# SBUF staging of the PSUM copies in the FFN up projection, for the two token halves of each weight block

A Trainium2 kernel in Tile, reviewed for correctness before it was run.

## The reference

~~~python
import jax
import jax.numpy as jnp
from jax import lax
import numpy as np
D_MODEL = 1024
BATCH = 1
SEQ = 1024
DEPTH = 2
N_META = 16
NORM_EPS = 1e-6
SSM_D_INNER = 2 * D_MODEL
SSM_HEAD_DIM = 64
SSM_HEADS = SSM_D_INNER // SSM_HEAD_DIM
SSM_GROUPS = 4
SSM_HEADS_PER_GROUP = SSM_HEADS // SSM_GROUPS
SSM_STATE = 128
SSM_CONV = 4
SSM_CHUNK = 256
SSM_CONV_DIM = SSM_D_INNER + 2 * SSM_GROUPS * SSM_STATE
SSM_IN_DIM = SSM_D_INNER + SSM_CONV_DIM + SSM_HEADS
SB_HEAD_DIM = 64
SB_HEADS = D_MODEL // SB_HEAD_DIM
SB_WIDTH = SB_HEADS * SB_HEAD_DIM
SB_Q_BLOCK = 128
D_FF = 256 * ((8 * D_MODEL // 3 + 255) // 256)
FFN_CONV = 3
kernel_name = 'hybrid_ssd_stickbreaking_yoco'
def _rmsnorm(x, g):
    x32 = x.astype(jnp.float32)
    y = x32 * lax.rsqrt(jnp.mean(x32 * x32, axis=-1, keepdims=True) + NORM_EPS)
    return (y * g.astype(jnp.float32)).astype(x.dtype)
def _causal_dwconv(x, w, bias):
    width = w.shape[0]
    L = x.shape[1]
    xp = jnp.pad(x, ((0, 0), (width - 1, 0), (0, 0)))
    y = xp[:, 0:L] * w[0] + bias
    for k in range(1, width):
        y = y + xp[:, k:k + L] * w[k]
    return y
def _ssd_mixer(u, w_in, conv_w, conv_b, dt_bias, a_log, d_skip, gate_g, w_out):
    b, L, _ = u.shape
    G, E, P, N, Q = SSM_GROUPS, SSM_HEADS_PER_GROUP, SSM_HEAD_DIM, SSM_STATE, SSM_CHUNK
    f32 = jnp.float32
    z, xbc, dt_raw = jnp.split(u @ w_in, [SSM_D_INNER, SSM_D_INNER + SSM_CONV_DIM], axis=-1)
    xbc = jax.nn.silu(_causal_dwconv(xbc, conv_w, conv_b))
    xs, b_in, c_in = jnp.split(xbc, [SSM_D_INNER, SSM_D_INNER + G * N], axis=-1)
    dt = jax.nn.softplus(dt_raw.astype(f32) + dt_bias.astype(f32))
    a = -jnp.exp(a_log.astype(f32))
    pf = (-N_META) % Q
    pe = (-(pf + L)) % Q
    nc = (pf + L + pe) // Q
    def to_chunks(t, tail):
        return jnp.pad(t, ((0, 0), (pf, pe), (0, 0))).reshape((b, nc, Q) + tail)
    x_c = to_chunks(xs, (G, E, P)).astype(f32)
    b_c = to_chunks(b_in, (G, N)).astype(f32)
    c_c = to_chunks(c_in, (G, N)).astype(f32)
    dt_c = to_chunks(dt, (G, E))
    xdt = x_c * dt_c[..., None]
    a_cs = jnp.cumsum(jnp.transpose(dt_c * a.reshape(G, E), (0, 3, 4, 1, 2)), axis=-1)
    causal = jnp.tril(jnp.ones((Q, Q), dtype=bool))
    decay_in = jnp.exp(jnp.where(causal, a_cs[..., :, None] - a_cs[..., None, :], -jnp.inf))
    cb = jnp.einsum('bclgn,bcsgn->bgcls', c_c, b_c)
    y_diag = jnp.einsum('bgcls,bgecls,bcsgep->bclgep', cb, decay_in, xdt)
    decay_to_end = jnp.exp(a_cs[..., -1:] - a_cs)
    chunk_states = jnp.einsum('bclgn,bgecl,bclgep->cbgepn', b_c, decay_to_end, xdt)
    chunk_decay = jnp.moveaxis(jnp.exp(a_cs[..., -1]), -1, 0)
    def step(state, inp):
        s_new, d = inp
        return state * d[..., None, None] + s_new, state
    _, prev_states = lax.scan(step, jnp.zeros((b, G, E, P, N), f32), (chunk_states, chunk_decay))
    y_off = jnp.einsum('bclgn,cbgepn,bgecl->bclgep', c_c, prev_states, jnp.exp(a_cs))
    y = (y_diag + y_off).reshape(b, nc * Q, SSM_D_INNER)[:, pf:pf + L]
    y = y + (xs.reshape(b, L, SSM_HEADS, P).astype(f32) * d_skip.astype(f32)[:, None]).reshape(b, L, SSM_D_INNER)
    hg = (y * jax.nn.silu(z.astype(f32))).reshape(b, L, G, SSM_D_INNER // G)
    hg = hg * lax.rsqrt(jnp.mean(hg * hg, axis=-1, keepdims=True) + NORM_EPS)
    hg = hg.reshape(b, L, SSM_D_INNER) * gate_g.astype(f32)
    return hg.astype(u.dtype) @ w_out
def _stick_breaking_attention(q, k, v):
    b, L, H, Dh = q.shape
    lp = -(-L // SB_Q_BLOCK) * SB_Q_BLOCK
    pad = ((0, 0), (0, lp - L), (0, 0), (0, 0))
    q, k, v = jnp.pad(q, pad), jnp.pad(k, pad), jnp.pad(v, pad)
    scale = Dh ** -0.5
    outs = []
    for i in range(lp // SB_Q_BLOCK):
        t0, t1 = i * SB_Q_BLOCK, (i + 1) * SB_Q_BLOCK
        logits = jnp.einsum('bthd,bshd->bhts', q[:, t0:t1], k[:, :t1]).astype(jnp.float32) * scale
        t_idx = t0 + jnp.arange(SB_Q_BLOCK)[:, None]
        s_idx = jnp.arange(t1)[None, :]
        visible = s_idx < t_idx
        log_keep = jnp.where(visible, jax.nn.log_sigmoid(-logits), 0.0)
        later = lax.cumsum(log_keep, axis=3, reverse=True) - log_keep
        log_w = jnp.where(visible, jax.nn.log_sigmoid(logits) + later, -jnp.inf)
        w = jnp.exp(log_w).astype(v.dtype)
        outs.append(jnp.einsum('bhts,bshd->bthd', w, v[:, :t1]))
    return jnp.concatenate(outs, axis=1)[:, :L]
def _conv_ffn(u, w_up, conv_w, conv_b, w_down):
    h = _causal_dwconv(u @ w_up, conv_w, conv_b)
    g, val = jnp.split(h, 2, axis=-1)
    return (jax.nn.silu(g) * val) @ w_down
def setup_inputs(seed: int = 0) -> dict:
    key = jax.random.key(seed)
    ks = jax.random.split(key, 32)
    n_a = DEPTH // 2
    n_b = DEPTH - n_a
    f32 = jnp.float32
    def nrm(k, shape, scale):
        return jax.random.normal(k, shape, f32) * scale
    def gain(k, shape):
        return 1.0 + 0.02 * jax.random.normal(k, shape, f32)
    dt0 = jnp.exp(jax.random.uniform(ks[6], (n_a, SSM_HEADS), f32, np.log(1e-3), np.log(1e-1)))
    dt_bias = dt0 + jnp.log(-jnp.expm1(-dt0))
    return {
        'x': jax.random.normal(ks[0], (BATCH, SEQ, D_MODEL), f32),
        'meta_tokens': nrm(ks[1], (N_META, D_MODEL), 1.0),
        'ssd_norm': gain(ks[2], (n_a, D_MODEL)),
        'ssd_w_in': nrm(ks[3], (n_a, D_MODEL, SSM_IN_DIM), D_MODEL ** -0.5),
        'ssd_conv_w': nrm(ks[4], (n_a, SSM_CONV, SSM_CONV_DIM), SSM_CONV ** -0.5),
        'ssd_conv_b': nrm(ks[5], (n_a, SSM_CONV_DIM), 0.02),
        'ssd_dt_bias': dt_bias,
        'ssd_a_log': jnp.log(jax.random.uniform(ks[7], (n_a, SSM_HEADS), f32, 1.0, 16.0)),
        'ssd_d_skip': jax.random.uniform(ks[8], (n_a, SSM_HEADS), f32, 0.5, 1.5),
        'ssd_gate_norm': gain(ks[9], (n_a, SSM_D_INNER)),
        'ssd_w_out': nrm(ks[10], (n_a, SSM_D_INNER, D_MODEL), SSM_D_INNER ** -0.5),
        'kv_norm': gain(ks[11], (D_MODEL,)),
        'w_kv': nrm(ks[12], (D_MODEL, 2 * SB_WIDTH), D_MODEL ** -0.5),
        'sb_norm': gain(ks[13], (n_b, D_MODEL)),
        'sb_w_q': nrm(ks[14], (n_b, D_MODEL, SB_WIDTH), D_MODEL ** -0.5),
        'sb_w_o': nrm(ks[15], (n_b, SB_WIDTH, D_MODEL), SB_WIDTH ** -0.5),
        'ffn_norm': gain(ks[16], (DEPTH, D_MODEL)),
        'ffn_w_up': nrm(ks[17], (DEPTH, D_MODEL, 2 * D_FF), D_MODEL ** -0.5),
        'ffn_conv_w': nrm(ks[18], (DEPTH, FFN_CONV, 2 * D_FF), FFN_CONV ** -0.5),
        'ffn_conv_b': nrm(ks[19], (DEPTH, 2 * D_FF), 0.02),
        'ffn_w_down': nrm(ks[20], (DEPTH, D_FF, D_MODEL), D_FF ** -0.5),
        'final_norm': gain(ks[21], (D_MODEL,)),
    }
def reference(x, meta_tokens, ssd_norm, ssd_w_in, ssd_conv_w, ssd_conv_b, ssd_dt_bias, ssd_a_log,
              ssd_d_skip, ssd_gate_norm, ssd_w_out, kv_norm, w_kv, sb_norm, sb_w_q, sb_w_o,
              ffn_norm, ffn_w_up, ffn_conv_w, ffn_conv_b, ffn_w_down, final_norm):
    b = x.shape[0]
    n_a = DEPTH // 2
    h = jnp.concatenate([jnp.broadcast_to(meta_tokens[None], (b, N_META, D_MODEL)).astype(x.dtype), x], axis=1)
    L = h.shape[1]
    k_shared = None
    v_shared = None
    for layer in range(DEPTH):
        if layer < n_a:
            h = h + _ssd_mixer(_rmsnorm(h, ssd_norm[layer]), ssd_w_in[layer], ssd_conv_w[layer],
                               ssd_conv_b[layer], ssd_dt_bias[layer], ssd_a_log[layer],
                               ssd_d_skip[layer], ssd_gate_norm[layer], ssd_w_out[layer])
        else:
            if layer == n_a:
                kv = _rmsnorm(h, kv_norm) @ w_kv
                k_shared, v_shared = jnp.split(kv.reshape(b, L, 2, SB_HEADS, SB_HEAD_DIM), 2, axis=2)
                k_shared, v_shared = k_shared[:, :, 0], v_shared[:, :, 0]
            j = layer - n_a
            q = (_rmsnorm(h, sb_norm[j]) @ sb_w_q[j]).reshape(b, L, SB_HEADS, SB_HEAD_DIM)
            o = _stick_breaking_attention(q, k_shared, v_shared).reshape(b, L, SB_WIDTH)
            h = h + o @ sb_w_o[j]
        h = h + _conv_ffn(_rmsnorm(h, ffn_norm[layer]), ffn_w_up[layer], ffn_conv_w[layer],
                          ffn_conv_b[layer], ffn_w_down[layer])
    return _rmsnorm(h, final_norm)[:, N_META:]
_drawn_inputs = setup_inputs
def setup_inputs(seed=0):
    import zlib
    import numpy as np
    out = dict(_drawn_inputs(seed))
    spreads = {}
    factors = {'ssd_gate_norm': 3.409,
     'kv_norm': 6.223,
     'sb_norm': 8.0,
     'ffn_norm': 3.678,
     'ffn_conv_b': 3.706,
     'final_norm': 2.754}
    for name, (base, spread) in spreads.items():
        noise = np.random.default_rng([zlib.crc32(name.encode()), seed]).standard_normal(out[name].shape)
        drawn = base * np.exp(spread * noise) if base else spread * noise
        out[name] = jnp.asarray(drawn.astype(out[name].dtype))
    for name, factor in factors.items():
        out[name] = (out[name] * factor).astype(out[name].dtype)
    return out
~~~

## The kernel before

This version passed the check below.

Parts that the change does not touch are left out, as marked.

~~~python
from contextlib import ExitStack
from itertools import chain, cycle
import concourse.bass as bass
import concourse.tile as tile
from concourse import mybir
from concourse._compat import with_exitstack
F32 = mybir.dt.float32
F32R = mybir.dt.float32r
AF = mybir.ActivationFunctionType
ALU = mybir.AluOpType
P = 128
D = 1024
KD = D // P
META = 16
SEQ = 1024
L = META + SEQ
EPS = 1e-6
CB = 116
CH = [(c * CB, min(CB, L - c * CB)) for c in range(9)]
TT = [(0, 348), (348, 348), (696, 344)]
TW = 352
QW = 1056
HALO = 4
NQ = 28
NFT = 12
FNS = (260, 256)
HB = 2
FW = 264
ORG = META - HB
GROUPS = 4
GH = 8
HEADS = GROUPS * GH
DI = 2048
ST = 128
FF = 2816
KF = FF // P
PAIRS = 8
SMB, LGB = 3, 2
DT0 = 0
LAG = 2
EARLY = 2
PACE = (2, 2, 2, 2, 1, 2, 2, 2, 1), (2, 2, 2, 2, 2, 2, 8, 5, 5), (2, 2, 2, 2, 2, 2, 8, 5, 5), (2, 2, 2, 2, 2, 2, 3, 3, 3)
NW = 8
SUMS = ((6, 1), (3, 6), (7, 6), (3, 5), (5, 7)), ((4, 7), (2, 1))
ORD = ((0, 0), (1, 0), (0, 1), (1, 1), (0, 2), (1, 2))
XC = [(c * P, min(P, L - c * P)) for c in range(9)]
XG = [(0, 3 * P), (3 * P, 3 * P), (6 * P, L - 6 * P)]
XB, SQD = 9, (1, 4, 7)
SCALE = 0.125
_PAR = {}
# ... lines 51 to 58 left out
NPAR = _n
class Trunk:
    def __init__(self, ctx, tc, a):
        self.tc, self.nc, self.a = tc, tc.nc, a
        nc = self.nc
        self.cp = ctx.enter_context(tc.tile_pool(name="cp", bufs=1))
        self.qp = ctx.enter_context(tc.tile_pool(name="qp", bufs=NQ))
        self.tmps = ctx.enter_context(tc.tile_pool(name="up", bufs=8))
        self.wp = ctx.enter_context(tc.tile_pool(name="wp", bufs=3))
        self.sp = ctx.enter_context(tc.tile_pool(name="sp", bufs=SMB, space=bass.MemoryType.PSUM))
        self.dp = ctx.enter_context(tc.tile_pool(name="dp", bufs=1, space=bass.MemoryType.DRAM))
# ... lines 70 to 76 left out
    def Q(self, s, dt=F32):
        return self.qp.tile([P, QW], dt, tag="Q", name=self.nm(s))
    def tmp(self, s):
        return self.tmps.tile([P, TW], F32, tag="U", name=self.nm(s))
    def mm(self, s="mm"):
        return self.lp.tile([P, 512], F32, tag="mm", name=self.nm(s), bufs=2)
    def sm(self, s="sm"):
        return self.sp.tile([P, 512], F32, tag="sm", name=self.nm(s))
    def lg(self, s="lg"):
        return self.lp.tile([P, 512], F32, tag="lg", name=self.nm(s), bufs=LGB)
    def banks(self):
        return self.tc.tile_pool(name=self.nm("lp"), bufs=1, space=bass.MemoryType.PSUM)
    def ex(self, s="ex"):
        return self.sp.tile([P, 512], F32, tag="ex", name=self.nm(s), bufs=1)
    def small(self, s):
        return self.cp.tile([P, 4], F32, tag=s, name=self.nm(s), bufs=4)
# ... lines 93 to 95 left out
    def consts(self):
        nc, cp = self.nc, self.cp
        self.params = cp.tile([P, NPAR], F32, tag="params", name="params")
        nc.gpsimd.dma_start(self.params, self.a["params"])
        self.ident = cp.tile([P, P], F32, tag="ident", name="ident")
# ... lines 101 to 103 left out
        self.fold = cp.tile([P, HEADS], F32, tag="fold", name="fold")
# ... lines 105 to 107 left out
        self.one = cp.tile([P, 1], F32, tag="one", name="one")
        nc.vector.memset(self.one, 1.0)
        self.ones = cp.tile([P, P], F32, tag="ones", name="ones")
        nc.vector.memset(self.ones, 1.0)
        self.eps = cp.tile([P, 1], F32, tag="eps", name="eps")
        nc.vector.memset(self.eps, EPS)
        self.less_gain = cp.tile([P, 2 * KD], F32, tag="less_gain", name="less_gain")
        nc.vector.tensor_scalar(self.less_gain, self.par("ffn_norm0", 0, 2 * KD), -1.0, None, op0=ALU.mult)
        self.zero = cp.tile([P, HALO], F32, tag="zero", name="zero")
        nc.vector.memset(self.zero, 0.0)
        self.past = cp.tile([P, CB], F32, tag="past", name="past")
# ... lines 119 to 121 left out
    def load_w(self, src, n, gain=None, pool=None, tags=("wh", "wl")):
        nc = self.nc
        pool = pool or self.wp
        w32 = self.wp.tile([P, 1024], F32, tag="w32", name=self.nm("w32"))
        nc.sync.dma_start(w32[:, :n], src)
        if gain is not None:
            v = w32[:, :n].rearrange("p (k c) -> p k c", k=KD)
            g = gain.unsqueeze(2).to_broadcast([P, KD, n // KD])
            nc.gpsimd.tensor_tensor(v, v, g, op=ALU.mult)
        wh = pool.tile([P, 1024], F32R, tag=tags[0], name=self.nm("wh"))
        wl = pool.tile([P, 1024], F32R, tag=tags[1], name=self.nm("wl"))
# ... lines 133 to 199 left out
    def norm(self, h, j, u):
        s0, n = TT[j]
        if u is None:
            u = [(self.Q("uh", F32R), self.Q("ul", F32R)) for _ in range(KD)] + [self.rp.tile([P, QW], F32, tag="r", name=self.nm("r"))]
# ... lines 204 to 244 left out
    def load_x(self, pool, mx):
        nc, a = self.nc, self.a
        H = HEADS
        ss = self.cp.tile([P, 9], F32, tag="ss0", name="ss0")
        nc.vector.memset(ss, 1.0)
        wdt = self.wp.tile([P, 1024], F32, tag="w32", name="wdt")
        self.ln_exp()
        d = self.dp.tile([KD, P, L], F32, tag="h0_d", name="h0_d")
        r9 = mx.tile([P, 3, 3], F32, tag="r9", name="r9")
        rx = mx.tile([P, 9], F32, tag="rx", name="rx")
        dt = []
        xs = []
        for c, (t0, n) in enumerate(XC):
            xt = pool.tile([P, D], F32, tag="x", name=self.nm("x"), bufs=XB)
# ... lines 259 to 278 left out
        def stream(j):
            g0, gn = XG[j]
            s0, nn = TT[j]
            for c in range(3 * j, 3 * j + 3):
                n = XC[c][1]
                t = self.wp.tile([P, D], F32, tag="wl", name=self.nm("junk"))
# ... lines 285 to 317 left out
        rd = self.dp.tile([9, P], F32, tag="r_d", name="r_d")
# ... lines 319 to 339 left out
    def dt_path(self, parts, r9, cp):
        nc, a = self.nc, self.a
        H, C = HEADS, 9 * HEADS
        heads = cp.tile([P, 2, H], F32, tag="heads", name="heads")
# ... lines 344 to 347 left out
        G = 3 * H
# ... lines 349 to 353 left out
        self.cols = cp.tile([P, 3, 9, H], F32, tag="cols", name="cols")
        R = slice(0, CB), slice(0, C)
# ... lines 356 to 384 left out
        self.cd = cp.tile([P, 9, H], F32, tag="cd", name="cd")
# ... lines 386 to 389 left out
        self.acs_d = self.dp.tile([9, H, CB], F32, tag="acs_d", name="acs_d")
        self.ea_d = self.dp.tile([9, H, CB], F32, tag="ea_d", name="ea_d")
# ... lines 392 to 411 left out
    def in_group(self, u, g, out, pool):
        def block(col, cv, i):
            row = []
            src, tile = self.in_block(u, col, cv, row)
            def first(w, j):
                if j == 0:
                    out[i] = pool.tile([P, L], F32, tag="row", name=self.nm("row"), bufs=1) if i == 4 and g % 2 == 0 else self.Q("xbc")
                    row.append(out[i])
                tile(w, j)
            return src, first
        return [block(2 * DI + g * P, 16 + g, 4), block(2 * DI + (GROUPS + g) * P, 20 + g, 5)] + [
            block(DI + (4 * g + q) * P, 4 * g + q, q) for q in range(4)]
    def gate_group(self, u, g, x, acc, later):
        nc = self.nc
        tt = nc.vector.tensor_tensor
        def block(q):
            def tile(w, j):
                s0, n = TT[j]
# ... lines 430 to 448 left out
            return self.a["w_in"][4 * g + q], tile
        return [block(q) for q in range(4)]
    def gate_norm(self, g, x, acc, j):
        s0, n = TT[j]
# ... lines 453 to 505 left out
    def ssd_decays(self, g, ct, c, pool):
# ... lines 507 to 510 left out
        dk = pool.tile([P, GH * CB], F32, tag="D", name=self.nm("D"))
# ... lines 512 to 515 left out
        if c:
            ce = pool.tile([P, GH * CB], F32, tag="E", name=self.nm("E"), bufs=2)
# ... lines 518 to 528 left out
    def ssd_front(self, g, x, bt, ct, c, dk, pool):
# ... lines 530 to 541 left out
        cbm = pool.tile([P, CB], F32, tag="cbm", name=self.nm("cbm"), bufs=2)
        tt(cbm[:n, :n], pcb[:n, :n], self.past[:n, :n], op=ALU.mult)
        xdt = pool.tile([P, GH, 64], F32, tag="xdt", name=self.nm("xdt"), bufs=2)
# ... lines 545 to 547 left out
        if c < 8:
            pb = self.sm("pb")
            nc.tensor.transpose(pb[:n, :P], bt[:, t0:e], self.ident)
            bk = pool.tile([P, P], F32, tag="bk", name=self.nm("bk"), bufs=2)
            nc.scalar.activation(bk[:n], pb[:n, :P], AF.Copy)
            xde = pool.tile([P, GH, 64], F32, tag="xde", name=self.nm("xde"), bufs=2)
            tt(xde[:n], xdt[:n], self.cols[:n, 2, cc, h0 : h0 + GH].unsqueeze(2).to_broadcast([n, GH, 64]), op=ALU.mult)
        return xdt, xde, bk
    def ssd_back(self, g, x, c, dk, ce, xdt, xde, bk, state, pool):
# ... lines 557 to 562 left out
        if c < 8:
            ps = self.lg("S")
            nc.tensor.matmul(ps, bk[:n], xde[:n].rearrange("p h d -> p (h d)"), start=True, stop=True)
            new = pool.tile([P, GH, 64], F32, tag="state", name=self.nm("state"), bufs=2)
# ... lines 567 to 583 left out
    def mixer(self, mx):
        with self.tc.tile_pool(name="start", bufs=3) as pool:
            hd, u, *dt = self.load_x(pool, mx)
            dt = self.dt_path(*dt, mx)
        with self.tc.tile_pool(name="ssd", bufs=3) as pool:
# ... lines 589 to 597 left out
            def gate(g):
# ... lines 599 to 602 left out
                def spill(q):
                    if q == 0:
                        yd[g] = self.dp.tile([4, P, L], F32, tag=f"y{g}_d", name=f"y{g}_d")
# ... lines 606 to 634 left out
            E = mybir.EngineType
# ... lines 636 to 693 left out
    def last_weights(self, src, pool):
        out = []
        for i in range(KD // 2):
            w32 = self.wp.tile([P, 1024], F32, tag="w32", name=self.nm("w32"))
            self.nc.sync.dma_start(w32.rearrange("p (r c) -> p r c", r=4), src[:, :, 2 * P * i : 2 * P * (i + 1)].rearrange("r p c -> p r c"))
            if i == 2:
                wh, wl = (self.wp.tile([P, 1024], F32R, tag=t, name=self.nm(t)) for t in ("wh", "wl"))
# ... lines 701 to 707 left out
    def enter_ffn(self, layer, h, last, w0, pool):
        nc, F = self.nc, FNS[layer]
        r = self.rp.tile([P, QW], F32, tag="r", name=self.nm("r"))
        edges = [0] + [HB + F * j for j in range(1, 5)]
        if layer == 0:
            edges[0] = HB
            nc.gpsimd.tensor_copy(r[:, :HB], self.zero[:, :HB])
        tiles = [(x, y - x) for x, y in zip(edges, edges[1:])]
        d = self.dp.tile([KD, P, 4 * F], F32, tag=f"hm{layer}", name=f"hm{layer}")
        banks = cycle((self.mm, self.lg, self.ex, self.mm, self.lg))
        ms = {}
        def quarter(j, work=iter(()), pulls=()):
            ws, ops, off = last[j // 2]
            i0 = 4 - len(ops)
            o, n = tiles[j]
            ms[j] = self.sm("ms")
            group = (KD, 2, 1, 1)[j]
            for f in range(KD):
                self.accumulate(h, f, o, n, lambda i, f: tuple(w[:, i0 + i] for w in ws[f]), ops, off, next(banks))
                q = self.tmp("sq")[:, :n]
                nc.scalar.activation(q, h[f][:, o : o + n], AF.Square)
                if f % group:
                    nc.vector.tensor_tensor(total, total, q, op=ALU.add)
                else:
                    total = q
                if f % group == group - 1:
                    nc.tensor.matmul(ms[j][:, :n], self.ones, total, start=f < group, stop=f == KD - 1, skip_group_check=True)
                for _ in range(pulls[f] if pulls else 0):
                    next(work, None)
            factors(j)
            store(j)
        def factors(j):
            o, n = tiles[j]
            c = r[:, o : o + n]
            b, ps = self.tmp("y")[:, :n], ms.pop(j)[:, :n]
            if j == 0:
                self.ln_exp()
            nc.scalar.activation(c, ps, AF.Ln, scale=1.0 / D, bias=self.eps)
            nc.scalar.activation(c, c, AF.Exp, scale=-0.5)
            nc.scalar.activation(b, c, AF.Square, scale=(0.5 / D) ** 0.5)
            stt = nc.vector.scalar_tensor_tensor
            stt(b, ps, EPS * D, b, op0=ALU.add, op1=ALU.mult)
            stt(c, b, 1.5, c, op0=ALU.subtract, op1=ALU.mult)
        def rest():
            forms.append(form_tiles())
            yield from self.forms(h, r, 1, layer, forms[1][1:], pool)
        def form_tiles():
            wide = [(self.Q("bh", F32R), self.Q("bl", F32R)) for _ in range(KD // 4)]
            for x in wide[1]:
                nc.gpsimd.memset(x.bitcast(F32)[:, HB + 2 * F : 2 * FW], 0.0)
            own = {i: (self.Q("bh", F32R), self.Q("bl", F32R)) for i in (0, 2, 3, 4, 6)}
            out = {i: [tuple(x[:, k * FW : k * FW + HB + F] for x in own[i]) for k in range(KD // 2)] for i in own}
            both = [tuple(x[:, k % 2 * 2 * FW : k % 2 * 2 * FW + HB + 2 * F] for x in wide[k // 2]) for k in range(KD // 2)]
            out[1] = [tuple(x[:, : HB + F] for x in hl) for hl in both]
            out[5] = [tuple(x[:, F :] for x in hl) for hl in both]
            two = lambda x, q: x[:, 2 * q * FW : 2 * (q + 1) * FW].rearrange("p (k c) -> p k c", k=2)[:, :, : HB + F]
            pairs = {i: [tuple(two(x, q) for x in own[i]) for q in range(KD // 4)] for i in (2, 3, 4, 6)}
            return out, out, both, pairs
        def store(j):
            for k in range(KD):
                nc.sync.dma_start(d[k, :, F * j : F * (j + 1)], h[k][:, HB + F * j : HB + F * (j + 1)])
        forms = [form_tiles()]
        w0 = self.up_weights(layer, 0, pool, w0)
        quarter(0)
        work = chain(self.forms(h, r, 0, layer, forms[0][1:], pool), self.scaled_tile(h, r, 2, layer))
        for j, pulls in ((1, (0, 0, 1, 1, 1, 1, 1, 1)), (2, (1, 1, 2, 2, 1, 2, 1, 2)), (3, (2,) * KD)):
            quarter(j, work, pulls)
        for _ in work:
            pass
        return d, w0, forms, rest()
    def scaled_tile(self, h, r, j, layer):
        F = FNS[layer]
        c = slice(F * j + HB * (j > 0), F * (j + 1) + HB)
        for k in range(KD):
            self.nc.vector.scalar_tensor_tensor(h[k][:, c], h[k][:, c], self.less_gain[:, KD * layer + k : KD * layer + k + 1], r[:, c], op0=ALU.mult, op1=ALU.mult)
            yield
    def ft(self, pool, s="ft"):
        return pool.tile([P, 2 * FW], F32, tag="ft", name=self.nm(s), bufs=NFT // 2)
    def forms(self, h, r, t, layer, tiles, pool):
        nc, F = self.nc, FNS[layer]
        N, N2 = HB + F, HB + 2 * F
        tt = nc.vector.tensor_tensor
        out, both, pairs = tiles
        s = slice(2 * F * t, 2 * F * t + N2)
        half = range(KD // 2)
        def parts(hl, x):
            nc.scalar.activation(hl[0], x, AF.Copy)
            tt(hl[1], x, hl[0].bitcast(F32), op=ALU.subtract)
        wide = {}
        def less(i, k, x, y):
            if k % 2 == 0:
                wide[i, k // 2] = self.ft(pool).rearrange("p (k c) -> p k c", k=2)[:, :, :N]
            z = wide[i, k // 2][:, k % 2]
            tt(z, x, y, op=ALU.subtract)
            return z
        def both_parts(i, q):
            parts(pairs[i][q], wide[i, q])
        b1, b2 = ([h[k + x][:, s] for k in half] for x in (0, KD // 2))
        b11, b12, b21, b22 = ([x[:, c] for x in b] for b in (b1, b2) for c in (slice(0, N), slice(F, N2)))
        t1, t2, t3, t4 = ({} for _ in range(4))
        if t == 0:
            scaled = self.scaled_tile(h, r, 0, layer)
            for k in half:
                next(scaled)
                parts(out[0][k], b11[k])
                yield
            for k in half:
                next(scaled)
                parts([x[:, :N] for x in both[k]], b21[k])
                yield
        else:
            for k in half:
                parts(out[0][k], b11[k])
                yield
        scaled = self.scaled_tile(h, r, 2 * t + 1, layer)
        for k in half:
            next(scaled)
            t1[k] = less(3, k, b12[k], b11[k])
            yield
        for k in half:
            next(scaled)
            t2[k] = less(2, k, b22[k], t1[k])
            if k % 2:
                both_parts(2, k // 2)
            yield
        for k in half:
            if k % 2 == 0:
                both_parts(3, k // 2)
            t3[k] = less(4, k, b22[k], b12[k])
            yield
        for k in half:
            c = slice(0 if t else N, N2)
            parts([x[:, c] for x in both[k]], b2[k][:, c])
            t4[k] = less(6, k, b21[k], t2[k])
            if k % 2:
                yield
        for i in (4, 6):
            for q in range(KD // 4):
                both_parts(i, q)
                yield
    def up_parts(self, t, n, own, b, pool):
        p, tags = (pool, ("fh", "fl")) if own else (self.wp, ("wh", "wl"))
        hi, lo = (p.tile([P, 1024], F32R, tag=tag, name=self.nm(tag)) for tag in tags)
        self.nc.scalar.activation(hi[:, :n], t, AF.Copy)
        (self.nc.vector if b < 2 else self.nc.gpsimd).tensor_tensor(lo[:, :n], t, hi[:, :n].bitcast(F32), op=ALU.subtract)
        return hi, lo
    def up_raw(self, layer, b):
        out = [self.wp.tile([P, 1024], F32, tag="w32", name=self.nm("w32")) for _ in range(2)]
        for t, i in zip(out, (b, KF + b)):
            self.nc.sync.dma_start(t, self.a["w_up"][layer, i])
        return out
    def up_sums(self, b, g, v, pool):
        H = D // 2
        tt = (self.nc.vector if b < 2 else self.nc.gpsimd).tensor_tensor
        x, y = (pool.tile([P, QW], F32, tag="x32", name=self.nm("x32"), bufs=2) for _ in range(2))
        tt(x[:, :H], v[:, :H], v[:, H:], op=ALU.add)
        tt(x[:, H:D], x[:, :H], g[:, :H], op=ALU.subtract)
        f2 = self.up_parts(x[:, :D], D, True, b, pool)
        tt(y[:, :H], g[:, :H], v[:, :H], op=ALU.subtract)
        tt(y[:, H:D], g[:, H:], x[:, H:D], op=ALU.subtract)
        return f2, self.up_parts(y[:, :D], D, True, b, pool)
    def up_weights(self, layer, b, pool, sums=None):
        H = D // 2
        g, v = self.up_raw(layer, b)
        f1 = self.up_parts(g, D, False, b, pool)
        f2, f3 = sums or self.up_sums(b, g, v, pool)
        f4 = self.up_parts(v[:, H:], H, False, b, pool)
        return [(*f1, 0), (*f1, H), (*f2, H), (*f2, 0), (*f3, 0), (*f3, H), (*f4, 0)]
    def up(self, layer, w0, forms, rest, pool):
        nc, F = self.nc, FNS[layer]
        tt = nc.vector.tensor_tensor
        N = HB + F
        cw, cb = f"ffn_conv_w{layer}", f"ffn_conv_b{layer}"
        d = self.dp.tile([KF, P, 4 * F], F32, tag=f"g{layer}", name=f"g{layer}")
        def block(b, t, w):
            def product(i, ps, start=True):
                wh, wl, c0 = w[i]
                for k in range(KD // 2):
                    c = slice(c0 + k * P, c0 + k * P + P)
                    self.mm3(ps[:, :N], wh[:, c], wl[:, c], *forms[t][0][i][k], start and k == 0, k == KD // 2 - 1, not start)
                return ps
            def conv(x, i, back=False):
                o = self.tmp("c")[:, :F]
                back = x[:, :F] if back else None
                self.conv(x, o, F, 3, HB, lambda q: self.par(cw, (KF * i + b) * 3 + q), self.par(cb, KF * i + b), last=back if i else None)
                if i == 0:
                    nc.scalar.activation(o if back is None else back, o, AF.Silu)
                return o if back is None else back
            def done(o, x, y, j):
                self.last_up = tt(o, x, y, op=ALU.mult)
                nc.sync.dma_start(d[b, :, F * j : F * j + F], o)
            def copy(ps):
                s = self.ft(pool)
                nc.scalar.activation(s[:, :N], ps[:, :N], AF.Copy)
                return s
            add = lambda o, x, y: tt(o[:, :N], x[:, :N], y[:, :N], op=ALU.add)
            x = product(0, self.mm("p"))
            p1 = copy(x)
            yield
            y = product(2, self.sm("p"))
            add(y, y, p1)
            u2 = copy(y)
            yield
            z = product(3, (self.ex if next(turn) else self.lg)("p"))
            p5 = copy(z)
            add(z, z, u2)
            yield
            g0 = conv(product(1, x, False), 0)
            yield
            add(p5, product(4, y, False), p5)
            v1 = conv(p5, 1)
            yield
            done(v1, conv(product(5, z, False), 0, True), v1, 2 * t + 1)
            yield
            done(g0, conv(product(6, y, False), 1, True), g0, 2 * t)
            yield
        turn = cycle((0, 0, 1))
        for b in range(KF):
            w = self.up_weights(layer, b, pool) if b else w0
            s, t = (block(b, t, w) for t in range(2))
            if b:
                for _ in zip(s, t):
                    pass
            else:
                next(rest)
                for _ in s:
                    for _ in range(3):
                        next(rest, None)
                for _ in t:
                    pass
        return d
    def down(self, layer, gd, hd, pool, after):
        nc, a, F = self.nc, self.a, FNS[layer]
        H, S = D // 2, 2 * F
        parts = [(0, S)] if S <= 512 else [(0, F), (F, F)]
        tt = nc.vector.tensor_tensor
        ADD, SUB = ALU.add, ALU.subtract
        half = lambda j: slice(S - S * j, 2 * S - S * j)
        def behind_up(ins):
            nosync = mybir.DependencyInfo(mybir.DependencyClass.NoSync, mybir.DependencyReason.DATA)
            self.tc.add_manual_dep(ins.ins, self.last_up.ins.name, nosync, reason="behind the up projection")
        def pair(t, w):
            return t[:, : 2 * w].rearrange("p (q c) -> p q c", q=2)
        class Set:
            def __init__(me, s):
                me.k, me.b, me.w = 2 * s, {}, {}
                me.tags = iter([(pool, "fh"), (pool, "fl"), (pool, "fh"), (pool, "fl")] if s % 2 else [(self.wp, "w32"), (pool, "x32"), (self.wp, "w32"), (self.wp, "w32")])
            def load_g(me, i, j):
                me.b[i, j] = pair(self.Q("b"), QW // 2)[:, :, :S]
                nc.sync.dma_start(me.b[i, j], gd[NW * i + me.k : NW * i + me.k + 2, :, half(j)].rearrange("q p c -> p q c"))
            def load_w(me, j, i):
                p, tag = next(me.tags)
                t = p.tile([P, QW if tag == "x32" else 1024], F32, tag=tag, name=self.nm("w"))[:, :D]
                nc.sync.dma_start(t.rearrange("p (q c) -> p q c", q=2), a["w_down"][layer, NW * i + me.k : NW * i + me.k + 2, :, H * j : H * j + H].rearrange("q p c -> p q c"))
                me.w[j, i] = t
            def operands(me, i):
                b, w = me.b, me.w
                b11, b12, b21, b22 = b[0, 0], b[0, 1], b[1, 0], b[1, 1]
                a11, a12, a21, a22 = w[0, 0], w[0, 1], w[1, 0], w[1, 1]
                if i == 7:
                    behind_up(tt(a21, a11, a21, op=SUB))
                    behind_up(tt(b12, b22, b12, op=SUB))
                elif i == 6:
                    tt(a21, a22, a21, op=SUB)
                    tt(b11, b11, b12, op=ADD)
                elif i == 5:
                    tt(a11, a11, a21, op=ADD)
                    tt(b12, b22, b11, op=SUB)
                elif i == 3:
                    tt(a21, a12, a21, op=SUB)
                elif i == 4:
                    tt(b11, b21, b11, op=SUB)
                x, y = {1: (b11, a11), 7: (b12, a21), 6: (b11, a21), 5: (b12, a11), 3: (b22, a21), 4: (b11, a22), 2: (b21, a12)}[i]
                gh, gl = (pair(self.Q(z, F32R), QW // 2)[:, :, :S] for z in ("gh", "gl"))
                wh, wl = (self.wp.tile([P, 1024], F32R, tag=z, name=self.nm(z)) for z in ("wh", "wl"))
                nc.scalar.activation(wh, y, AF.Copy)
                tt(wl, y, wh.bitcast(F32), op=SUB)
                nc.scalar.activation(gh, x, AF.Copy)
                tt(gl, x, gh.bitcast(F32), op=SUB)
                return gh, gl, wh, wl
        kinds = cycle((self.mm, self.sm, self.lg, self.sm, self.mm, self.sm, self.lg, self.ex))
        def part(ps, op, f, t, first):
            gh, gl, wh, wl = op
            o, n = parts[t]
            for q in range(2):
                c, e = slice(q * H + f * P, q * H + f * P + P), slice(o, o + n)
                self.mm3(ps[:, :n], wh[:, c], wl[:, c], gh[:, q, e], gl[:, q, e], first and q == 0, not first and q == 1)
        def sums():
            for todo in SUMS:
                for f in range(4):
                    for x, y in todo:
                        tt(acc[x, f], acc[x, f], acc[y, f], op=ADD)
                        yield
        FIRST = ("g", 0, 0), ("w", 0, 0), ("g", 1, 1), ("g", 0, 1), ("w", 1, 0), ("w", 1, 1), ("w", 0, 1), ("g", 1, 0)
        NEXT = {5: FIRST[:2], 3: FIRST[2:3] + FIRST[4:5], 4: FIRST[3:4] + FIRST[5:6], 2: FIRST[6:]}
        rounds = [[Set(s) for s in (r, r + 1)] for r in range(0, NW // 2, 2)]
        def load(sets, what):
            for kind, i, j in what:
                for x in sets:
                    (x.load_g if kind == "g" else x.load_w)(i, j)
        load(rounds[0], FIRST)
        h = [self.Q("h") for _ in range(KD)]
        a16 = [self.Q("p") for _ in range(4)]
        a7 = [self.Q("p") for _ in range(2)]
        acc = {}
        for f in range(4):
            acc[1, f], acc[6, f] = a16[f][:, :S], a16[f][:, S : 2 * S]
            acc[7, f] = a7[f // 2][:, f % 2 * S : f % 2 * S + S]
            acc[2, f], acc[3, f] = h[f][:, half(0)], h[f][:, half(1)]
            acc[4, f], acc[5, f] = h[4 + f][:, half(0)], h[4 + f][:, half(1)]
        def add(i, f, t, ps, first):
            o, n = parts[t]
            x = acc[i, f][:, o : o + n]
            if first and i in (1, 5, 6, 7):
                nc.scalar.activation(x, ps[:, :n], AF.Copy)
            else:
                tt(x, x, ps[:, :n], op=ADD)
        rows = range(2 * NW, KF)
        ws, us = [], {}
        def weights(b, hi, lo):
            w32 = self.wp.tile([P, 1024], F32, tag="w32", name=self.nm("w32"))
            nc.sync.dma_start(w32, a["w_down"][layer, b])
            nc.scalar.activation(hi, w32, AF.Copy)
            tt(lo, w32, hi.bitcast(F32), op=SUB)
            ws.append((hi, lo))
        def tokens(x):
            us[x] = []
            for b in rows:
                t = self.Q("g", F32R)
                hi, lo = t[:, :S], t[:, QW // 2 : QW // 2 + S]
                nc.sync.dma_start(lo.bitcast(F32), gd[b, :, S * x : S * x + S])
                nc.scalar.activation(hi, lo.bitcast(F32), AF.Copy)
                tt(lo, lo.bitcast(F32), hi.bitcast(F32), op=SUB)
                us[x].append((hi, lo))
        own = lambda: (pool.tile([P, 1024], F32R, tag=z, name=self.nm(z)) for z in ("fh", "fl"))
        common = lambda: (self.wp.tile([P, 1024], F32R, tag=z, name=self.nm(z)) for z in ("wh", "wl"))
        plan = [(r, i, x) for r in range(len(rounds)) for i in (1, 7, 6, 5, 3, 4, 2) for x in range(2)]
        made = {}
        def make(n):
            if n < len(plan):
                r, i, x = plan[n]
                made[n] = rounds[r][x].operands(i)
                if r + 1 < len(rounds) and i in NEXT:
                    load([rounds[r + 1][x]], NEXT[i])
        make(0)
        for m in range(0, len(plan), 2):
            r, i, _ = plan[m]
            last = r + 1 == len(rounds)
            ps = {}
            if r == 0 and i == 7:
                for f in range(KD):
                    nc.sync.dma_start(h[f][:, : 2 * S] if f < 4 else h[f][:, half(0)], hd[f] if f < 4 else hd[f, :, half(0)])
            if last and i == 2:
                h22 = [self.Q("h22") for _ in range(2)]
                h22 = [h22[f // 2][:, f % 2 * S : f % 2 * S + S] for f in range(4)]
                for f in range(4):
                    nc.sync.dma_start(h22[f], hd[4 + f, :, half(1)])
            for x in range(2):
                make(m + x + 1)
                if last and i == 4 and x:
                    weights(rows[0], *own())
                if last and i == 2 and not x:
                    tokens(0)
                    weights(rows[1], *own())
                    weights(rows[2], *(self.Q(z, F32R)[:, :D] for z in ("wh", "wl")))
                    for b in rows[3:]:
                        weights(b, *common())
                for t, f in ((t, f) for t in range(len(parts)) for f in range(4)):
                    if x == 0:
                        ps[t, f] = next(kinds)("acc")
                    part(ps[t, f], made[m + x], f, t, x == 0)
                    if x == 1:
                        add(i, f, t, ps.pop((t, f)), r == 0)
                del made[m + x]
        banks = cycle((self.mm, self.mm, self.ex, self.lg, self.lg))
        res, work = None, sums()
        for j in range(4):
            out = h if j > 1 else h[:4] + h22
            for f in range(KD):
                self.accumulate(out, f, F * j, F, lambda i, f: (ws[i][0][:, f * P : f * P + P], ws[i][1][:, f * P : f * P + P]), us[j // 2], S * (j // 2), next(banks))
                for _ in range(2 if j == 0 else 1):
                    next(work, None)
            if j == 0:
                tokens(1)
            else:
                if j == 1:
                    for f in range(4):
                        tt(acc[5, f], acc[5, f], h22[f], op=ADD)
                res = after(h, j - 1, res)
        return res
    def heads(self, u, p, pool):
        nc, a = self.nc, self.a
        class Pair:
            def __init__(me):
                me.w, me.qd, me.ps = {}, {}, {}
                me.late, me.old = [], []
            def load(me, kind):
                src, gain = {"k": (a["w_kv"][p], "kv_norm"), "q": (a["w_q"][p], "sb_norm"), "v": (a["w_kv"][PAIRS + p], "kv_norm")}[kind]
                w32 = self.wp.tile([P, 1024], F32, tag="w32", name=self.nm("w32"))
# ... lines 1107 to 1109 left out
                elif kind == "v":
                    me.v = pool.tile([P, 9, P], F32, tag="v", name=self.nm("v"), bufs=2)
                    me.ends = pool.tile([P, 9], F32, tag="ends", name=self.nm("ends"), bufs=2)
# ... lines 1113 to 1117 left out
                def part_halves():
                    me.w[kind] = [self.wp.tile([P, 1024], F32R, tag=t, name=self.nm(t)) for t in ("wh", "wl")]
# ... lines 1120 to 1125 left out
            def half(me, kind, j, h):
                s0, n = TT[j]
                if h == 0:
                    me.ps[kind, j] = self.pj.tile([P, 512], F32, tag="mm", name=self.nm("pj"), bufs=2)
# ... lines 1130 to 1162 left out
            def stack(me, j, q):
                n = TT[j][1]
                out = []
                for a, own in enumerate((slice(0, 64), slice(64, P))):
                    t = self.Q("qs", F32R) if j else pool.tile([P, 2 * TW], F32R, tag="qs", name=self.nm("qs"), bufs=2)
# ... lines 1168 to 1187 left out
    def token_factors(self, r, pool):
        nc = self.nc
        self.rt = pool.tile([P, 9], F32, tag="rt", name=self.nm("rt"), bufs=1)
# ... lines 1191 to 1198 left out
    def weigh(self, i, jj, qd, ks, prev, pool, ps):
# ... lines 1200 to 1204 left out
        kp = pool.tile([P, 2, TW], F32, tag="kp", name=self.nm("kp"), bufs=6)
# ... lines 1206 to 1249 left out
    def attention(self, u, pool):
        od = self.dp.tile([PAIRS, P, L], F32, tag="o_d", name="o_d")
# ... lines 1252 to 1258 left out
        both = lambda p: p.tile([P, 2, 512], F32, tag="lg2", name=self.nm("lg"))
# ... lines 1260 to 1314 left out
    def o_proj(self, hd, od, pool):
# ... lines 1316 to 1318 left out
        F = FNS[1]
# ... lines 1320 to 1342 left out
    def finish_tile(self, h, j):
        nc, out = self.nc, self.a["out"]
        if j == 0:
            self.gfin = self.wp.tile([P, D], F32, tag="w32", name="gfin")
# ... lines 1347 to 1352 left out
        def flip(t0, b):
# ... lines 1354 to 1356 left out
            return p
        if not last:
            accs = self.square_sum([h[k][:, s0 : s0 + n] for k in range(KD)], n, D)
            pss = self.sm("fs")
# ... lines 1361 to 1366 left out
        else:
            s2 = self.cp.tile([P, 2, 2], F32, tag="fs2", name="fs2")
            flipped = {(i, b): flip(t0, b) for i, t0 in chunks for b in range(2)}
            for i, _ in chunks:
                for b in range(2):
                    p, q = flipped[i, b], self.wp.tile([P, D], F32, tag="wl", name=self.nm("junk"))[:, :512]
                    if b:
                        c = self.wp.tile([P, D], F32, tag="wh", name=self.nm("copy"))[:, :512]
# ... lines 1375 to 1381 left out
        for i, t0 in chunks:
            y = self.Q("y")[:, :D]
            for b in range(2):
# ... lines 1385 to 1389 left out
                if last:
                    nc.sync.dma_start(out[t0 : t0 + P, w], y[:, w])
            if not last:
                nc.sync.dma_start(out[t0 : t0 + P, :], y)
    def run(self, ctx):
        tc = self.tc
        with self.banks() as self.lp:
            with tc.tile_pool(name="mx", bufs=1) as mx:
                hd, y3, yd, y2, end = self.mixer(mx)
            self.rp = ctx.enter_context(tc.tile_pool(name="rp", bufs=1))
            with tc.tile_pool(name="ff0", bufs=2) as pool:
                d, *forms = self.out_proj(hd, y3, yd, y2, end, pool)
                g = self.up(0, *forms, pool)
                h1 = self.dp.tile([KD, P, L], F32, tag="h1_d", name="h1_d")
# ... lines 1404 to 1408 left out
        with tc.tile_pool(name="att", bufs=2) as pool, self.banks() as self.lp:
            E = mybir.EngineType
            with tc.manual_schedule(engines={E.PE, E.DVE, E.Activation, E.Pool}):
                od = self.attention(u, pool)
        with tc.tile_pool(name="ff1", bufs=2) as pool, self.banks() as self.lp:
# ... lines 1414 to 1454 left out
def kernel(**inputs):
# ... lines 1456 to 1460 left out
    a = {k: nc.dram_tensor(f"in_{k}", v.shape, mybir.dt.from_np(v.dtype), kind="ExternalInput").ap() for k, v in arrays.items()}
    a["out"] = nc.dram_tensor("out_0", (SEQ, D), F32, kind="ExternalOutput").ap()
# ... lines 1463 to 1467 left out
~~~

## The change

In `up`, each weight block runs two generators in lockstep, one per token half, and each copies three partial products from PSUM to SBUF. The change packs the copies of both halves into one `ft` tile per product, half `t` taking columns `t * FW` to `t * FW + FW`. A block then takes three `ft` tiles instead of six, so more of the next block's copies can begin while the current block is still being finished. Block 0 runs its two halves one after the other between the remaining form work, so there each half keeps its own tiles.

~~~diff
--- before.py
+++ after.py
@@ -878,9 +878,9 @@
         tt = nc.vector.tensor_tensor
         N = HB + F
         cw, cb = f"ffn_conv_w{layer}", f"ffn_conv_b{layer}"
         d = self.dp.tile([KF, P, 4 * F], F32, tag=f"g{layer}", name=f"g{layer}")
-        def block(b, t, w):
+        def block(b, t, w, copies):
             def product(i, ps, start=True):
                 wh, wl, c0 = w[i]
                 for k in range(KD // 2):
                     c = slice(c0 + k * P, c0 + k * P + P)
@@ -895,22 +895,24 @@
                 return o if back is None else back
             def done(o, x, y, j):
                 self.last_up = tt(o, x, y, op=ALU.mult)
                 nc.sync.dma_start(d[b, :, F * j : F * j + F], o)
-            def copy(ps):
-                s = self.ft(pool)
+            def copy(i, ps):
+                if i not in copies:
+                    copies[i] = self.ft(pool)
+                s = copies[i][:, t * FW : t * FW + FW]
                 nc.scalar.activation(s[:, :N], ps[:, :N], AF.Copy)
                 return s
             add = lambda o, x, y: tt(o[:, :N], x[:, :N], y[:, :N], op=ALU.add)
             x = product(0, self.mm("p"))
-            p1 = copy(x)
+            p1 = copy(1, x)
             yield
             y = product(2, self.sm("p"))
             add(y, y, p1)
-            u2 = copy(y)
+            u2 = copy(2, y)
             yield
             z = product(3, (self.ex if next(turn) else self.lg)("p"))
-            p5 = copy(z)
+            p5 = copy(5, z)
             add(z, z, u2)
             yield
             g0 = conv(product(1, x, False), 0)
             yield
@@ -923,9 +925,10 @@
             yield
         turn = cycle((0, 0, 1))
         for b in range(KF):
             w = self.up_weights(layer, b, pool) if b else w0
-            s, t = (block(b, t, w) for t in range(2))
+            copies = {}
+            s, t = (block(b, t, w, copies if b else {}) for t in range(2))
             if b:
                 for _ in zip(s, t):
                     pass
             else:
~~~

## The check

The check is the build for the chip, then a run in the instruction-level simulator with its race detector on. The run must end, and the outputs must be finite and agree with the reference within bounds. The ways it can end:

A. it passes
B. a data race: two accesses to the same memory (SBUF, PSUM or DRAM) that nothing orders, a PSUM bank conflict among them
C. a semaphore race: a wait that different increments can meet, or an increment or clear that is not ordered with a wait and can change what the wait sees
D. deadlock or hang: instructions wait on each other for ever, whether the build finds the cycle, the simulator stops, or the run times out
E. NaN or inf turns up in an output or on the way
F. wrong values: finite, but they differ from the reference by more than the check allows
G. a read of memory that was never written or still holds another tile's data, or an access out of bounds
H. the build refuses the kernel: no space, an operand or instruction that the hardware rules do not allow, or a check of the builder such as low-precision accumulation
I. the chip stops the program with an error

## The review, before the run

**Sharing and column ranges.** `ft` allocates `[P, 2 * FW]`, which is 528 columns with `FW = 264`. The slice `copies[i][:, t * FW : t * FW + FW]` gives 0..263 for `t = 0` and 264..527 for `t = 1`.
- ACT writes `s[:, :N]` with `N = HB + F`, which is 262 in layer 0 and 258 in layer 1. The halves never touch.
- Byte offset 1056 is a multiple of 4, so the fp32 start is legal under the alignment rule on the Trainium skill's page "SBUF — State Buffer". All partition starts stay 0.

**Reads of unwritten bytes.** `add` reads `[:, :N]` only.
- `conv(p5, 1)` has three taps and a halo of 2, so it needs columns 0..F+1, exactly N.
- The body of `self.conv` is not shown. The earlier version also wrote only N columns of a wider tile and passed, so its reads must stay inside N.
- It now receives a slice instead of a tile. `o` was already a slice, and slices of slices are used elsewhere, as in `acc[i, f][:, o : o + n]`.

**Keys and closures.** The keys are 1, 2 and 5 for `p1`, `u2` and `p5`, all distinct, so no copy overwrites another live one.
- `copies` is rebound on every `b`, so no tile is reused across blocks by mistake.
- `block` is a generator, but its arguments are bound at the call, and the unpacking into `s, t` consumes the generator expression at once.
- For `b == 0`, `copies if b else {}` is evaluated per call and yields two separate dicts. The `t` inside `copy` is the parameter of `block`.

**Order of accesses.** For `b > 0`, `zip(s, t)` alternates the two generators.
- ACT writes half 0 of a tile, then half 1. DVE reads half 0 in a later step of `s`, then half 1 in the same step of `t`.
- Each half has its own write-then-read dependency, which Tile records. If Tile tracked the whole tile instead, the extra edges would all point forward in code order, so no cycle appears.
- Both generators yield seven times with all work before the last yield. `zip` stopping on `s` therefore loses nothing from `t`.
- The in-place `add(p5, product(4, y, False), p5)` touches only its own half.

**Slots.** Tag `ft` has `NFT // 2 = 6` slots.
- In block 0 the `forms` sums and the private copies follow the same sequence as before. The sums peak at six: two wide tiles each for products 2, 4 and 6. `p5` of `s` is last read at the fifth step, before those for product 6 are first written.
- Sharing in block 0 would have held `s`'s tiles until `t` ran, through all of `rest`. The separate dicts avoid that.
- From block 1 on, three tiles are taken per block, so two blocks fit. Block `b + 2` waits on reads made by block `b`, which lie earlier in code order.
- First writes of a tag go in code order and code order fits in six slots, so greedy reordering cannot strand an instruction.

**PSUM.** The bank tags, counts and order of products are untouched: `mm` 2, `sm` 3, `lg` 2, `ex` 1. More run-ahead by the ACT copies may shift times, but Tile orders accesses to a bank and its reuse. The start and accumulate flags passed to `mm3` do not change, so the rule about `first_mm` on the Trainium skill's page "PSUM — Partial Sum Buffer" is met as before.

**Other ordering.** `self.last_up` is still the last product on DVE, so the manual dependency in `down` keeps its meaning. No new DMA or hand-written semaphore exists.

**Numerics.** Every value goes through the same operations in the same order, in fp32.

**Least trust.** The slot pressure on `ft` where block 0, the second `forms` pass and block 1 meet deserves the least trust. The count above closes it, because demand never exceeds the earlier version's.

Chances: A 94%, B 1%, C 0.5%, D 2%, E 0.3%, F 0.7%, G 0.7%, H 0.7%, I 0.1%.

Forecast: A

## The result

The version passed the check. It also gave the right result on a Trainium2 chip.

## An earlier try

An earlier version of this change deadlocked:

~~~text
DeadlockException: Deadlock detected!
Tile fh_1212_9047 (needed by I-9049, InstActivation from kernel.py::851) is waiting for a slot of tag 'fh' of pool 'ff0' (bufs=2); all of that tag's slots are held by fh_1009_7657, fh_1011_7663.
Tile wh_1216_9057 (needed by I-9059, InstActivation from kernel.py::851) is waiting for a slot of tag 'wh' of pool 'wp' (bufs=3); all of that tag's slots are held by wh_1083_8020, wh_1085_8024, wh_1208_9039.
Tile w32_1264_9553 (needed by I-9555, InstDMACopy from kernel.py::857) is waiting for a slot of tag 'w32' of pool 'wp' (bufs=3); all of that tag's slots are held by w32_1207_9036, w32_1235_9294, w32_1236_9295.
Tile x32_1239_9302 (needed by I-9304, InstTensorTensor from kernel.py::863) is waiting for a slot of tag 'x32' of pool 'ff0' (bufs=2); all of that tag's slots are held by x32_1210_9043, x32_1211_9044.
[cut]
~~~

From that version to this one:

~~~diff
--- before.py
+++ after.py
@@ -921,19 +921,19 @@
             yield
             done(v1, conv(product(5, z, False), 0, True), v1, 2 * t + 1)
             yield
             done(g0, conv(product(6, y, False), 1, True), g0, 2 * t)
             yield
         turn = cycle((0, 0, 1))
         for b in range(KF):
             w = self.up_weights(layer, b, pool) if b else w0
             copies = {}
-            s, t = (block(b, t, w, copies) for t in range(2))
+            s, t = (block(b, t, w, copies if b else {}) for t in range(2))
             if b:
                 for _ in zip(s, t):
                     pass
             else:
                 next(rest)
                 for _ in s:
                     for _ in range(3):
                         next(rest, None)
                 for _ in t:
~~~

## Why

**Block 0 decides it.** In block 0 the `s` half runs to its end with `next(rest, None)` called three times after each step, and `t` runs only afterwards. The earlier try differs from this version only in passing `copies` to both halves in block 0 as well, and it deadlocked. So `copies if b else {}` removes the deadlock.

**The slot count behind it.** Tag `ft` has `NFT // 2 = 6` slots. With sharing in block 0, the first writes in code order are:
- the tile for `p1`, then the one for `u2`;
- the two `wide[3, ·]` tiles, with the one for `p5` written after `wide[3, 1]`;
- `wide[2, 0]`, which takes the sixth slot.

`less(2, 2, ...)` then needs a seventh slot, for `wide[2, 1]`. That waiter stands before `t` in code. The shared tiles were first written earlier, but their last readers are in `t`, after the waiter.

The waiter cannot be passed. `t` reads `p1` in `add(y, y, p1)` with its product 2, whose operand `forms[1]` needs `wide[2, 1]`. The shared `u2` and `p5` tiles wait behind that. `wide[2, 0]` is freed only by `less(6, 1, ...)`, and `wide[3, 1]` only after `less(2, 3, ...)`, which writes into the missing tile.

Only `wide[3, 0]` could be freed ahead of time, by `both_parts(3, 0)`. That call must first write a `Q` tile. The two form sets take 14 `Q` tiles each, which is all of `NQ = 28`. If `h` also sits in eight `Q` tiles, 14 + 6 + 8 is 28 at this point and no slot is free. The lines that allocate `h` are left out, so this last link is a reading.

**The printed waits lie downstream.** Read as creation order, the tile numbers fit `up_weights`: `w32_1207` is `v`, `wh_1208` comes from `f1`, `x32_1210` and `x32_1211` are `x` and `y`, `fh_1212` comes from `f2` and `wh_1216` from `f4`. The holders `fh_1009` and `fh_1011` are two numbers apart, as `f2` and `f3` are. They are the previous pair in a tag of two slots, while a shared block makes only 29 tiles. So the holders belong to block 0 and the waiter to block 1. The holders come first in code, and block 1 waits for block 0 to finish with them. The line for `ft` is not among those printed before the cut.

**Why this version fits.** With separate dicts in block 0, `p1`, `u2` and `p5` of `s` are last read at steps two, three and five of `s`, none of which reads anything that `rest` writes. In code order at most five `ft` tiles are then live. From block 1 on, `zip(s, t)` lets `t` read each shared tile one turn after `s`. At most two are live in code order, against three before the change.

**Values.** The slice `t * FW : t * FW + FW` keeps the halves apart: `N` is at most 262 and `FW` is 264. A step of `F` would have overlapped by `HB = 2` columns and given wrong sums (not run). The keys 1, 2 and 5 differ. If `u2` and `p5` shared a key, the copy of `z` would overwrite `u2` before `add(z, z, u2)` (not run).

**Not settled.** The body of `self.conv` is not printed. That it reads only N columns rests on both versions passing. No timing is shown, so whether later blocks overlap more is open.

## On a chip

The deadlock over slots belongs to the build, and this version also gave the right result on a Trainium2 chip, so correctness rests on that run and not on the simulator alone. Whether packing the copies makes the up projection faster is left open; nothing shown measures it.

## The review in hindsight

The forecast was right. The step that decided it was: "Sharing in block 0 would have held `s`'s tiles until `t` ran, through all of `rest`. The separate dicts avoid that." That is the earlier try's deadlock, read from the loop that runs `s` with `rest` and `t` only afterwards.

One count is loose. "The sums peak at six: two wide tiles each for products 2, 4 and 6" does not hold in code order: `less(6, 1, ...)`, the last reader of `wide[2, 0]`, comes before the first write of `wide[6, 1]`, so five are live. Five are already live earlier, at `wide[2, 1]`, while the `wide[3, ·]` tiles, `wide[2, 0]` and `p5` are still held, and that is where sharing would have needed the seventh slot. The error was on the safe side.

The closing argument, "code order fits in six slots, so greedy reordering cannot strand an instruction", was checked for `ft` alone. It is sound only when every tag involved fits in code order. The other tags keep their tiles in this change and the version before it passed, which supports them but does not prove them: a change in when `ft` slots are freed can shift the order in which other tags' tiles are released. The run settles it.

## What to carry to other kernels

When two consumers are packed into one tile, the slot is held until the slower one has read it. Check every place where the two do not run in lockstep: here blocks 1 and up alternate the halves, and block 0 does not.
In such a place, list the first writes of the tag in code order with the last reader of each tile, and see whether a release depends on work behind the next first write. In a deadlock message, waits of later code on tiles of earlier code can be mere consequences; look for what keeps the earliest holder from finishing.
